# A change to a kernel

A Trainium2 kernel in Tile. Each change is traced through the code before it is run; then its result is given, and at the end why.

## The inputs

From the reference program:

~~~python
D_MODEL = 1024
BATCH = 1
SEQ = 256
DEPTH = 2
DEC_BATCH = 8
DEC_SEQ = 4
PAST_LEN = 2048
PAGE_SIZE = 128
CHUNK = 64
BR_W = D_MODEL // 2
N_BRANCH = 3
M_HEADS = 4
M_HD = BR_W // M_HEADS
M_W = M_HEADS * M_HD
G_HEADS = 4
G_DK = BR_W // (2 * G_HEADS)
G_DV = BR_W // G_HEADS
G_KW = G_HEADS * G_DK
G_VW = G_HEADS * G_DV
G_RANK = 16
G_TAU = 16.0
S_HD = 64
S_HEADS = BR_W // S_HD
S_W = S_HEADS * S_HD
S_GROUPS = 2
S_HG = S_HEADS // S_GROUPS
S_STATE = 64
S_CONV = 4
S_XBC = S_W + 2 * S_GROUPS * S_STATE
P_HEADS = 8
P_NKEYS = 128
P_EXPERTS = P_NKEYS * P_NKEYS
P_QDIM = 256
P_HALF = P_QDIM // 2
P_TOPK = 16
P_BLOCK = 128
DN_ALPHA = (2.0 * DEPTH) ** 0.25
DN_BETA = (8.0 * DEPTH) ** -0.25
EPS = 1e-5
IN_SIZES = (M_W, M_W, M_W, M_W, M_HEADS, M_HEADS,
            G_KW, G_KW, G_VW, G_VW, G_RANK,
            S_W, S_XBC, S_HEADS,
            N_BRANCH * D_MODEL)
IN_W = sum(IN_SIZES)
kernel_name = 'hybrid_mlstm_gla_ssd_peer_step'
~~~

The reference program's inputs, by name, type and shape:

~~~text
x_prompt: float32 [1, 256, 1024]
x_sample: float32 [8, 4, 1024]
state_mlstm_C: float32 [2, 8, 4, 128, 128]
state_mlstm_n: float32 [2, 8, 4, 128]
state_mlstm_m: float32 [2, 8, 4]
state_gla_S: float32 [2, 8, 4, 64, 128]
state_ssm_h: float32 [2, 8, 8, 64, 64]
state_conv: float32 [2, 8, 3, 768]
w_in: float32 [2, 1024, 7968]
m_i_bias: float32 [2, 4]
m_f_bias: float32 [2, 4]
m_norm: float32 [2, 512]
g_a_up: float32 [2, 16, 256]
g_a_bias: float32 [2, 256]
g_norm: float32 [2, 512]
s_conv_w: float32 [2, 4, 768]
s_conv_b: float32 [2, 768]
s_dt_bias: float32 [2, 8]
s_A_log: float32 [2, 8]
s_D: float32 [2, 8]
s_norm: float32 [2, 512]
w_branch: float32 [2, 3, 512, 1024]
w_out: float32 [2, 1024, 1024]
ln1_g: float32 [2, 1024]
ln1_b: float32 [2, 1024]
p_wq: float32 [2, 1024, 2048]
p_keys: float32 [2, 8, 2, 128, 128]
p_u: float32 [2, 16384, 1024]
p_v: float32 [2, 16384, 1024]
ln2_g: float32 [2, 1024]
ln2_b: float32 [2, 1024]
~~~

## The kernel

This version passes the check below. Parts that the changes do not touch are left out, as marked.

~~~python
import math
from contextlib import ExitStack
import concourse.bass as bass
import concourse.tile as tile
from concourse import mybir
F32 = mybir.dt.float32
F32R = mybir.dt.float32r
BF16 = mybir.dt.bfloat16
F16 = mybir.dt.float16
I32 = mybir.dt.int32
I16 = mybir.dt.int16
U8 = mybir.dt.uint8
U32 = mybir.dt.uint32
AF = mybir.ActivationFunctionType
OP = mybir.AluOpType
AX = mybir.AxisListType
PSUM = bass.MemoryType.PSUM
DEPTH = 2
T = 288
TP = 256
SEGS = ((0, 128), (128, 128), (256, 32))
NEG = -1.0e30
ALPHA = (2.0 * DEPTH) ** 0.25
EPS = 1e-5
J1 = 100
NGATE = 12
NW2 = 12
NROW = 8
NS2 = 4
NST = 6
NRAW, NHI = 3, 4
SIGP = 3
STEPS = 80
SIGM = 4
SIGS = 6
START = 12
TINY = 3
NO = 2
NG = 8
NB = 16
NGB = 4
XPRE = (3, 7)
PEX = 6
RU = (0.25, 0.5, 1.05)
GS = 2.0 ** 15
RATE = (24, 30, 18, 6, 24, 14, 12)
PC = {}
# ... lines 48 to 50 left out
    PC[_name] = _n
    _n += _w
NPC = _n
C_SMALL, C_XBC, C_MQ, C_MK, C_MV, C_GQK, C_GV, C_SZ, C_MO, C_GR, C_GATE = 0, 1, 7, 11, 15, 19, 23, 27, 31, 35, 39
BRANCHES = (2, 0, 1)
def bc(ap, shape):
    return ap.to_broadcast(shape)
class Kernel:
    def __init__(self, tc, I, O, stop=None, dbg=None):
        self.tc, self.nc, self.I, self.O, self.stop, self.dbg = tc, tc.nc, I, O, stop, dbg
        nc = self.nc
        self.pe, self.ve, self.ac, self.gp, self.sy = nc.tensor, nc.vector, nc.scalar, nc.gpsimd, nc.sync
    def dump(self, name, ap):
        if self.dbg is not None and name in self.dbg:
            self.sy.dma_start(self.dbg[name], ap)
    def ps_pj(self, name):
        return self.psum.tile([128, 512], F32, tag="pj", name=name, bufs=2)
    def ps_rc(self, name):
        return self.psum.tile([128, 512], F32, tag="rc", name=name, bufs=6)
    def build(self):
        tc = self.tc
        with ExitStack() as ctx:
            self.manual = ctx.enter_context(ExitStack())
            self.cpool = ctx.enter_context(tc.tile_pool(name="const", bufs=1))
            self.stream = ctx.enter_context(tc.tile_pool(name="stream", bufs=2))
            self.keep = ctx.enter_context(tc.tile_pool(name="keep", bufs=1))
            self.psum = ctx.enter_context(tc.tile_pool(name="psum", bufs=1, space=PSUM))
            with tc.tile_pool(name="ctmp", bufs=1) as self.ctmp:
                self.constants()
            self.xT = self.keep.tile([128, 8, T], F32, name="xT")
            self.operands()
            for L in range(DEPTH):
                self.L = L
                self.layer()
                if self.stop is not None and self.stop[1] == L:
                    return
            for k in range(8):
                self.sy.dma_start(self.O["y"][:, k], self.xT[:, k])
    def operands(self):
        self.xh = self.keep.tile([128, 8, T], F32R, tag="xh", name="xh")
        self.xl = self.keep.tile([128, 8, T], F32R, tag="xl", name="xl")
    def constants(self):
        ve, gp = self.ve, self.gp
        def const(shape, dt, name):
            t = self.cpool.tile(shape, dt, name=name)
            setattr(self, name, t)
            return t
        def temp(shape, dt, name):
            return self.ctmp.tile(shape, dt, name=name)
        jp = temp([128, 128], I32, "jp")
        gp.iota(jp, pattern=[[1, 128]], base=0, channel_multiplier=-1)
        ident = const([128, 128], F32, "ident")
        ve.tensor_scalar(ident, jp, 0.0, None, op0=OP.is_equal)
        negm = const([128, 128], F32, "negm")
        ve.tensor_scalar(negm, jp, 0.0, NEG, op0=OP.is_lt, op1=OP.mult)
# ... lines 106 to 119 left out
    def constants2(self):
        ve, gp, ident, negm = self.ve, self.gp, self.ident, self.negm
        def temp(shape, dt, name):
            return self.mx.tile(shape, dt, tag="w5", name=name, bufs=8)
        tj = temp([128, 128], I32, "tj")
        gp.iota(tj, pattern=[[1, 128]], base=0, channel_multiplier=0)
        si = temp([128, 1], I32, "si")
        gp.iota(si, pattern=[[0, 1]], base=0, channel_multiplier=1)
# ... lines 128 to 131 left out
        ve.tensor_scalar(ts, si, 31, None, op0=OP.bitwise_and)
        ve.tensor_scalar(ts, ts, 2, None, op0=OP.logical_shift_right)
# ... lines 134 to 136 left out
        ve.tensor_scalar(ti, tj, 2, None, op0=OP.logical_shift_right)
        ve.tensor_scalar(ta, ti, tf, NEG, op0=OP.not_equal, op1=OP.mult)
# ... lines 139 to 144 left out
        ve.tensor_scalar(aident, ident, ALPHA, None, op0=OP.mult)
        sel32 = self.sel32
        ve.tensor_copy(tf, si)
        ve.tensor_scalar(ta, tj, tf, None, op0=OP.subtract)
        ve.tensor_copy(ti, ta)
        ve.tensor_scalar(ti, ti, 31, None, op0=OP.bitwise_and)
# ... lines 151 to 161 left out
    def constants3(self):
        gp, mx = self.gp, self.mx
        rm = self.rm = mx.tile([128, T], F32, tag="rm", name="rm")
        gp.memset(rm, 1.0)
        rb = self.rb = mx.tile([4, T], F32, tag="rb", name="rb")
# ... lines 167 to 170 left out
        selg = self.selg = mx.tile([8, 4, 128], F32, tag="selg", name="selg")
        for g in range(2):
            gp.tensor_copy(selg[:, :, g * 64:(g + 1) * 64],
                           bc(self.ident[:8, 4 * g:4 * g + 4].unsqueeze(2), [8, 4, 64]))
    def split(self, r, hi, lo, eng=None):
        self.ac.activation(hi, r, AF.Copy)
        (eng or self.ve).tensor_tensor(lo, r, hi.bitcast(F32), op=OP.subtract)
    def load(self, src):
        r = self.stream.tile([128, 8, 128], F32, tag="raw", name="raw", bufs=NRAW)
        self.sy.dma_start(r, src)
        return r
    def hilo(self, r, half, eng=None):
        p = self.stream.tile([128, 8, 128], F32R, tag="hl", name="hl", bufs=NHI)
        hi, lo = p[:, :4], p[:, 4:]
        self.split(r[:, 4 * half:4 * half + 4], hi, lo, eng)
        return hi, lo
    def whole(self, r, eng=None):
        hi, lo = (self.stream.tile([128, 8, 128], F32R, tag="hl", name="hl", bufs=NHI) for _ in range(2))
        self.split(r, hi, lo, eng)
        return hi, lo
    def prefetch(self, srcs, n):
        self.ahead = [(self.load(src), [None, None]) for src in srcs]
        for r, parts in self.ahead[:n]:
            parts[:] = [self.hilo(r, h) for h in range(2)]
    def presplit(self, half):
        r, parts = self.ahead[0]
        parts[half] = self.hilo(r, half, self.gp)
    def weights(self, src, eng=None):
        r, parts = self.ahead.pop(0) if self.ahead else (self.load(src), [None, None])
        if not any(parts):
            hi, lo = self.whole(r, eng)
            return [hi[:, k] for k in range(8)], [lo[:, k] for k in range(8)]
        parts = [parts[i] or self.hilo(r, i) for i in range(2)]
        return [[parts[k // 4][i][:, k % 4] for k in range(8)] for i in range(2)]
    def proj(self, src, name, n=T, eng=None):
        wh, wl = self.weights(src, eng)
        ps = self.ps_pj(name)[:, :n]
        for k in range(8):
            self.pe.matmul(ps, wh[k], self.xh[:, k, :n], start=(k == 0), stop=False)
            self.pe.matmul(ps, wh[k], self.xl[:, k, :n], start=False, stop=False)
        for k in range(8):
            self.pe.matmul(ps, wl[k], self.xh[:, k, :n], start=False, stop=(k == 7))
        return ps
    def pc(self, name, i=0, lo=0, hi=128):
        return self.par[lo:hi, PC[name] + i:PC[name] + i + 1]
    def layer(self):
        tc, L, I = self.tc, self.L, self.I
# ... lines 218 to 224 left out
        self.par = self.pars[L]
        with tc.tile_pool(name="mix", bufs=1) as self.mx:
# ... lines 227 to 233 left out
    def params(self, L):
        if L == 0:
            self.pars = {}
        self.pars[L] = self.keep.tile([128, NPC], F32, tag="par", name="par", bufs=2)
        self.gp.dma_start(self.pars[L], self.I["par"][L])
    def add(self, src, operands, dones):
        self.jobs += [(src, operands[i], dones[i]) for i in range(2)]
    def add_x(self, src, xh, xl, done):
        self.add(src, [[(xh[:, 4 * i + k], xl[:, 4 * i + k]) for k in range(4)] for i in range(2)], (None, done))
    def add_z(self, j, done):
        self.add_x(self.I["win"][self.L, j], self.xh, self.xl, done)
    def feed(self):
# ... lines 246 to 251 left out
        ps = None
        while True:
# ... lines 254 to 264 left out
            if first:
                ps = self.ps_pj("pz")[:, :T]
            for m, (xh, xl) in enumerate(operands):
                last = m == 3 and done is not None
                self.pe.matmul(ps, hi[:, m], xh, start=(first and m == 0), stop=False)
                yield 1
                self.pe.matmul(ps, hi[:, m], xl, start=False, stop=False)
                yield 1
                self.pe.matmul(ps, lo[:, m], xh, start=False, stop=last)
                if last:
                    done(ps)
                    ps = None
# ... lines 277 to 279 left out
            self.fed = k // 2
    def leave(self):
        self.ahead = [(self.raws[i], [self.parts.get(2 * i + h) for h in range(2)])
                      for i in sorted(self.raws) if i >= self.last]
    def pump(self, n):
        for _ in range(n):
            if next(self.feeder) == 0:
                return False
        return True
    def until(self, job):
        while not (job() if callable(job) else self.fed >= job):
            assert self.pump(1)
    def all_gates(self, n):
        return all((n, o) in self.gates for o in range(8))
    def exp_ln(self):
        self.ac.add_instruction(mybir.InstLoadActFuncSet(name=self.nc.get_next_instruction_name(), act_func_set_id=6))
    def z4(self, name, dt=F32, tag=None):
        return self.mx.tile([128, 4, T], dt, tag=tag or name, name=name)
    def w2(self, name, n=128):
        if n == 128:
            return self.mx.tile([128, 512], F32, tag="w2", name=name, bufs=NW2)
        return self.mx.tile([128, 128], F32, tag="w5", name=name, bufs=8)
    def stack(self, name, x, width, left):
        t = self.mx.tile([128, 512], F32R, tag="w2", name=name, bufs=NW2)[:, :width]
        self.ac.activation(t[0:32], x, AF.Copy)
        i, j = (32, 64) if left else (64, 32)
        self.ac.activation(t[j:j + 32], x, AF.Copy)
        self.ve.tensor_tensor(t[i:i + 32], x, t[0:32].bitcast(F32), op=OP.subtract)
        return t
    def masked(self, t, h, bh):
        vm = self.mx.tile([128, 512], F32R, tag="w2", name="vm", bufs=NW2).rearrange("p (b d) -> p b d", d=128)
        for b in range(4):
            self.ac.activation(vm[:96, b], t[:96, h * 128:(h + 1) * 128].bitcast(F32), AF.Copy,
                               scale=self.bm8[:96, 4 * bh + b:4 * bh + b + 1])
        return vm
    def st2(self, name, shape, src):
        t = self.mx.tile(shape, F32, tag="st2", name=name, bufs=NST)
        self.sy.dma_start(t, src)
        return t
    def row(self, name, p):
        return self.mx.tile([p, T], F32, tag="row", name=name, bufs=NROW)
    def mixers(self):
        ve, ac, pe, L, I, mx = self.ve, self.ac, self.pe, self.L, self.I, self.mx
        self.jobs, self.fed = [], 0
        self.feeder = self.feed()
        NXP = 3 + TP + 56
        xp = []
        for half in range(2):
            t = mx.tile([128, 3, NXP], F32, tag=f"mixed{half}", name=f"xp{half}")
# ... lines 329 to 331 left out
        cst = mx.tile([128, 6, 8, 3], F32, tag="cst", name="cst")
        self.gp.dma_start(cst, I["conv"][L])
        self.constants3()
        self.xs = [mx.tile([128, T], F32, tag="xs", name="xs", bufs=5) for _ in range(4)]
        self.bcs = mx.tile([128, 2, T], F32, tag="bc", name="bcs")
# ... lines 337 to 339 left out
        self.ss = mx.tile([128, 4, T], F32, tag="sg4", name="ss", bufs=3)
# ... lines 341 to 344 left out
        for base, dst, scale in ((C_MQ, self.q, 128 ** -0.5), (C_MK, self.k, 1.0), (C_MV, self.v, 1.0)):
            for h in range(4):
                self.add_z(base + h, lambda ps, d=dst[:, h], s=scale: ac.activation(d, ps, AF.Copy, scale=s))
        self.gqk, self.gv = self.z4("gqk"), self.z4("gv")
# ... lines 349 to 354 left out
        self.so = mx.tile([128, 4, T], F32, tag="sg4", name="so", bufs=3)
# ... lines 356 to 387 left out
    def add_gates(self, i, j):
        for i in range(i, j):
            n, o = divmod(i, 8)
            def done(ps, n=n, o=o):
                g = self.gates[n, o] = self.mx.tile([128, T], F32, tag="gate", name="gate", bufs=NGATE)
                self.gate(ps, g)
            done.n = n
            self.add_z(C_GATE + i, done)
    def gate(self, ps, dst, kind=None):
        self.ac.activation(dst, ps, AF.Sigmoid if self.sig else AF.Copy)
        if not self.sig:
            self.raw_gates.append((dst, kind))
    def gate_r(self, ps, i):
        if i == 0:
            self.sr = self.mx.tile([128, 4, T], F32, tag="sg4", name="sr", bufs=3)
        self.ac.activation(self.sr[:, i], ps, AF.Copy)
        self.sr_done = i == 3
    def sigmoids(self, n, kinds=(None, "so")):
        while any(k in kinds for _, k in self.raw_gates):
            i = [k in kinds for _, k in self.raw_gates].index(True)
            g, _ = self.raw_gates.pop(i)
            self.ac.activation(g, g, AF.Sigmoid)
            self.pump(n)
# ... lines 411 to 423 left out
    def mix(self, ps, n, o):
        ve, mo, g = self.ve, self.mixed[o // 4][:, o % 4], self.gates[n, o]
        if n == 0:
            ve.tensor_tensor(mo, ps, g, op=OP.mult)
        else:
            ve.tensor_tensor(g, ps, g, op=OP.mult)
            ve.tensor_tensor(mo, mo, g, op=OP.add)
        if n == 2:
            self.dump(f"mixed{self.L}_{o}", mo)
            for i in [o - 1] * (o > 0) + [7] * (o == 7):
                self.split(self.mixed[i // 4][:, i % 4], self.mh[:, i], self.ml[:, i])
    def rows(self, ps):
        ve, ac = self.ve, self.ac
        z0 = self.row("z0", 128)
        ac.activation(z0, ps, AF.Identity, bias=self.pc("zb"))
        u0 = self.row("u0", 128)
        ac.activation(u0, z0, AF.Abs)
        ac.activation(u0, u0, AF.Exp, scale=-1.0)
        ac.activation(u0, u0, AF.Ln, bias=1.0)
# ... lines 443 to 450 left out
    def convolve(self, ps, c):
        ve, ac = self.ve, self.ac
# ... lines 453 to 455 left out
        NO = TP + 56
# ... lines 457 to 462 left out
        def late():
            ex = self.w2("cvx")[:, :NO]
            ac.activation(ex, cv, AF.Sigmoid)
            x = self.xs[c] if c < 4 else self.bcs[:, c - 4]
            ve.tensor_tensor(x[:, :TP], cv[:, :TP], ex[:, :TP], op=OP.mult)
            s = lambda a: a[:, TP:].rearrange("p (b r) -> p b r", r=7)[:, :, 3:7]
            ve.tensor_tensor(x[:, TP:].rearrange("p (b r) -> p b r", r=4), s(cv), s(ex), op=OP.mult)
        self.late = late
    def ssd(self):
        ve, ac, gp, pe, L, I, O, mx = self.ve, self.ac, self.gp, self.pe, self.L, self.I, self.O, self.mx
        act4, act2, dt = self.xs, self.bcs, self.dt
        if self.dbg:
            for i in range(4):
                self.dump(f"act{L}_{i}", act4[i])
        acol = mx.tile([8, 1], F32, tag="acol", name="acol")
        ac.activation(acol, self.pc("alog", 0, 0, 8), AF.Exp)
        rs = mx.tile([128, T], F32, tag="rs", name="rs", bufs=2)
        ve.memset(rs, 0.0)
        ve.tensor_copy(rs[0:8], dt)
        da = self.row("da", 8)
        ve.tensor_scalar(da, dt, acol, -1.0, op0=OP.mult, op1=OP.mult)
        lam = self.row("lam", 8)
        ve.tensor_tensor_scan(lam, self.rm[:8], da, 0.0, op0=OP.mult, op1=OP.add)
        ve.tensor_scalar(rs[32:40], lam, -1.0, None, op0=OP.mult)
        dl = self.row("dl", 8)
        for c0, c in ((0, 128), (TP, 4)):
            c1 = TP if c0 == 0 else T
            v = lam[:, c0:c1].rearrange("p (n t) -> p n t", t=c)
            ve.tensor_tensor(dl[:, c0:c1].rearrange("p (n t) -> p n t", t=c),
                             bc(v[:, :, c - 1:c], [8, (c1 - c0) // c, c]), v, op=OP.subtract)
        ac.activation(rs[64:72], dl, AF.Exp)
        hP = mx.tile([128, 4, 64], F32, tag="hP", name="hP")
        ys = act4
        self.pump(START)
        yield 1
        for sg, (c0, n) in enumerate(SEGS):
            cols = slice(c0, c0 + n)
            smp = sg == 2
            if sg == 1:
                cso = mx.tile([128, 6, 9, 3], F32, tag="cso", name="cso")
# ... lines 503 to 513 left out
            col = mx.tile([128, 128], F32, tag="col", name="col", bufs=3)
# ... lines 515 to 522 left out
            if smp:
                bt = [mx.tile([32, 4, 128], F32, tag="st2", name="bt", bufs=NST) for _ in range(2)]
# ... lines 525 to 527 left out
            else:
                bt = mx.tile([128, 128], F32, tag="bt", name="bt", bufs=2)
# ... lines 530 to 643 left out
        hi, lo = self.z4("bsh", F32R), []
        for i in range(4):
            lo.append(mx.tile([128, T], F32R, tag="xs", name="bsl", bufs=5))
# ... lines 647 to 651 left out
    def mlstm(self):
        ve, ac, gp, pe, L, I, O, mx = self.ve, self.ac, self.gp, self.pe, self.L, self.I, self.O, self.mx
        q, k, v = self.q, self.k, self.v
        nS = mx.tile([128, 4, 8], F32, tag="nS", name="nS")
        gp.dma_start(nS, I["n"][L])
        mS = mx.tile([4, 8], F32, tag="mS", name="mS")
# ... lines 658 to 662 left out
        ve.tensor_tensor(c, li, b, op=OP.subtract)
        rs = mx.tile([128, T], F32, tag="rs", name="rs", bufs=2)
        ve.memset(rs, 0.0)
        ve.tensor_copy(rs[0:4], c)
        M = lf
        ve.tensor_tensor_scan(M, self.rb, c, 0.0, op0=OP.add, op1=OP.max)
        mp = mx.tile([4, 10], F32, tag="mp", name="mp")
# ... lines 670 to 678 left out
        ve.tensor_tensor(m, b, M, op=OP.add)
        ex = mx.tile([4, 2 * T + 10], F32, tag="ex", name="ex")
# ... lines 681 to 691 left out
        mo = mx.tile([4, 9], F32, tag="mo", name="mo")
# ... lines 693 to 701 left out
        ec = mx.tile([128, 4, 10], F32, tag="ec", name="ec")
        ac.activation(ec, pec, AF.Copy)
        CP = mx.tile([128, 4, 128], F32, tag="CP", name="CP")
        nP = mx.tile([128, 4], F32, tag="nP", name="nP")
        hm = q
        for sg, (c0, n) in enumerate(SEGS):
# ... lines 708 to 712 left out
            if smp:
                CS = {}
                def load(u):
                    h, bh = divmod(u, 2)
                    CS[u] = self.st2("CS", [128, 4, 128], I["C"][L][:, h, 4 * bh:4 * bh + 4])
                def mask(u):
                    h, bh = divmod(u, 2)
                    return self.masked(vst, h, bh)
# ... lines 721 to 724 left out
            col = mx.tile([128, 128], F32, tag="col", name="col", bufs=3)
# ... lines 726 to 743 left out
            if smp:
                vm = mask(0)
                wgm = mx.tile([32, 4, 8], F32, tag="wgm", name="wgm")
# ... lines 747 to 803 left out
            if smp:
                yield 1
                for u in range(8):
# ... lines 807 to 809 left out
                    S = CS[u]
# ... lines 811 to 866 left out
        hi, lo = self.z4("bmh", F32R, "mk"), self.z4("bml", F32R, "mv")
# ... lines 868 to 887 left out
    def gla(self):
        ve, ac, gp, pe, L, I, O, mx = self.ve, self.ac, self.gp, self.pe, self.L, self.I, self.O, self.mx
        gau = mx.tile([16, 256], F32, tag="gau", name="gau")
        gp.dma_start(gau, I["gau"][L])
        s2 = lambda name: mx.tile([128, 2, T], F32, tag="s2", name=name, bufs=NS2)
# ... lines 893 to 906 left out
        TAU = 1.0 / 16.0
        q, k = qk[:, 0:2], qk[:, 2:4]
        att = [self.w2(f"att{s}").rearrange("p (h t) -> p h t", t=128) for s in range(2)]
        att.append(mx.tile([32, 4, 32], F32, tag="att2", name="att2"))
        def scores(lhs, rhs, sg):
            c0, n = SEGS[sg]
            pa = [self.ps_rc(f"pa{h2}")[:, :2 * n].rearrange("p (h t) -> p h t", t=n) for h2 in range(2)]
            for h in range(4):
                r, hp = slice(64 * (h % 2), 64 * (h % 2) + 64), h // 2
                pe.matmul(pa[h % 2][:n, hp], lhs[r, hp, c0:c0 + n], rhs[r, hp, c0:c0 + n], start=True, stop=True)
            return pa
# ... lines 918 to 923 left out
        def decayed(l):
            B = 1 << l
            nt = T if l < 2 else TP
            X = s2("X")
# ... lines 928 to 939 left out
        for l in range(7):
# ... lines 941 to 943 left out
            else:
                QE = s2("QE")
                ac.activation(QE, lam, AF.Exp, scale=TAU)
                ends = mx.tile([128, 2, 10], F32, tag="ends", name="ends")
                ve.tensor_copy(ends[:, :, 0:2], lam[:, :, 127:TP:128])
                ve.tensor_copy(ends[:, :, 2:], lam[:, :, TP + 3::4])
                KE = lam
                for c0, c1, n, e in ((0, TP, 128, ends[:, :, 0:2]), (TP, T, 4, ends[:, :, 2:])):
                    a = lambda x: x[:, :, c0:c1].rearrange("p h (n t) -> p h n t", t=n)
                    ve.tensor_tensor(a(KE), bc(e.unsqueeze(3), [128, 2, (c1 - c0) // n, n]), a(lam), op=OP.subtract)
                ac.activation(KE, KE, AF.Exp, scale=TAU)
                el = mx.tile([128, 2, 8], F32, tag="el", name="el")
                ve.tensor_copy(el, QE[:, :, TP + 3::4])
                elc = mx.tile([128, 2], F32, tag="elc", name="elc")
                ve.tensor_copy(elc, QE[:, :, TP - 1])
                ve.tensor_tensor(QE, QE, q, op=OP.mult)
                QS = mx.tile([128, 2, 2, 32], F32, tag="QS", name="QS")
# ... lines 961 to 963 left out
            yield 1
            for sg, (c0, n) in enumerate(SEGS):
                if c0 < nt:
                    pa = scores(X, X, sg)
                    for h2 in range(2):
                        ve.copy_predicated(att[sg][:n, h2::2], bc(self.masks[:n, None, l, :n], [n, 2, n]), pa[h2][:n])
        yield 1
        SP = mx.tile([128, 2, 128], F32, tag="SP", name="SP")
        hg = v
        for sg, (c0, n) in enumerate(SEGS):
# ... lines 974 to 976 left out
            if smp:
                SS = {}
                def load(u):
                    hp, bh = divmod(u, 2)
                    SS[u] = self.st2("SS", [128, 4, 128], I["S"][L][:, hp, 4 * bh:4 * bh + 4])
                def mask(h, bh):
                    return self.masked(vst, h, bh)
# ... lines 984 to 988 left out
            vt = self.w2("vt")
            ac.activation(vt[:n], pv[:n], AF.Copy)
            pk = self.ps_rc("pk")
            for hp in range(2):
                pe.transpose(pk[:n, hp * 128:(hp + 1) * 128], KE[:, hp, cols], self.ident)
            kt = self.w2("kt")
            ac.activation(kt[:n, :256], pk[:n, :256], AF.Copy)
            if smp:
                kst = self.stack("kst", pk[:32, :256], 256, True)
                own = self.w2("own")[:, :256].rearrange("p (g k) -> p g k", k=128)
                gp.memset(own, 0.0)
                kz = mx.tile([128, 2, 2, 128], F32R, tag="w2", name="kz", bufs=NW2)
# ... lines 1001 to 1018 left out
            if smp:
                for u in range(4):
# ... lines 1021 to 1023 left out
                    S = SS[u]
# ... lines 1025 to 1065 left out
        hi, lo = self.z4("bgh", F32R, "gqk"), self.z4("bgl", F32R, "mq")
        for i in range(6):
# ... lines 1068 to 1072 left out
            if i > 1:
                ve.tensor_tensor(lo[:, i - 2], hg[:, i - 2], hi[:, i - 2].bitcast(F32), op=OP.subtract)
            yield 1
        self.sigmoids(SIGM)
        self.until(lambda: self.all_gates(2))
        self.mh = self.keep.tile([128, 8, T], F32R, tag="xh", name="mh")
        self.ml = self.keep.tile([128, 8, T], F32R, tag="xl", name="ml")
        self.branch(2, hi, [lo[:, i] for i in range(4)])
        self.ending()
    def silu(self, ps, dst):
        if self.late:
            self.late()
            self.late = None
        ex = self.row("sx", 128)
        self.ac.activation(ex, ps, AF.Sigmoid)
        self.ve.tensor_tensor(dst, ps, ex, op=OP.mult)
    def rsqrt(self, dst, x, count, temp, n=128, between=()):
        ve, ac = self.ve, self.ac
        v, q = temp(), temp()
        ac.activation(dst, x, AF.Ln, bias=self.epsc[:n, 0:1], scale=1.0 / count)
        ac.activation(dst, dst, AF.Exp, scale=-0.5, bias=self.lnhalf[:n, 0:1])
        ve.tensor_scalar(v, x, -1.0 / count, -EPS, op0=OP.mult, op1=OP.add)
        for f in between:
            f()
        ac.activation(q, dst, AF.Square, scale=2.0)
        ve.tensor_tensor(v, v, q, op=OP.mult)
        ve.scalar_tensor_tensor(dst, v, 3.0, dst, op0=OP.add, op1=OP.mult)
    def ending(self):
        ve, gp, L, I, xT = self.ve, self.gp, self.L, self.I, self.xT
        self.psum6 = self.row("psum6", 128)
        def out(ps, o):
            ve.scalar_tensor_tensor(xT[:, o], xT[:, o], ALPHA, ps, op0=OP.mult, op1=OP.add)
            self.ended = o == 7
            if 0 < o < 6:
                ve.tensor_tensor(self.psum6, xT[:, 0] if o == 1 else self.psum6, xT[:, o], op=OP.add)
        for o in range(8):
            self.add_x(I["wout"][L, o], self.mh, self.ml, lambda ps, o=o: out(ps, o))
        self.last = len(self.jobs) // 2
        for m in range(4):
            self.jobs += [(I["wq"][L, m], None, None)] * 2
    def merge(self):
        ve, ac, gp, pe, xT = self.ve, self.ac, self.gp, self.pe, self.xT
        self.until(self.last - 1)
        self.exp_ln()
        pm1 = self.ps_rc("pm1")[:, :T]
        pe.matmul(pm1, self.ones, self.psum6, start=True, stop=True)
        pvar, pm2 = self.ps_rc("pvar")[:, :T], self.ps_rc("pm2")[:, :T]
        sq = {}
        def centre(o):
            ve.scalar_tensor_tensor(xT[:, o], pm1, -1.0 / 768, xT[:, o], op0=OP.mult, op1=OP.add)
            sq[o] = self.w2("sqn")[:, :T]
            ac.activation(sq[o], xT[:, o], AF.Square)
        def add_up(o):
            pe.matmul(pvar, self.ones, sq[o], start=(o == 0), stop=(o == 7))
            if o > 5:
                pe.matmul(pm2, self.ones, xT[:, o], start=(o == 6), stop=(o == 7))
        self.pump(5)
        for o in range(7):
            centre(o)
            self.pump(2)
            if o > 1:
                add_up(o - 2)
        while not self.ended:
            self.pump(1)
        centre(7)
        for o in range(5, 8):
            add_up(o)
        m = self.row("mun", 128)
        ac.activation(m, pm2, AF.Copy, scale=1.0 / 1024)
        v = self.row("vn", 128)
        ac.activation(v, pm2, AF.Square, scale=1.0 / 1024)
        ve.scalar_tensor_tensor(v, pvar, 1.0 / 1024, v, op0=OP.mult, op1=OP.subtract)
        rstd = self.row("rsn", 128)
        for o in range(4, 8):
            gp.tensor_tensor(xT[:, o], xT[:, o], m, op=OP.subtract)
        self.rsqrt(rstd, v, 1, lambda: self.w2("nt")[:, :T], between=[
            lambda o=o: ve.tensor_tensor(xT[:, o], xT[:, o], m, op=OP.subtract) for o in range(4)])
        self.xh = self.keep.tile([128, 8, T], F32R, tag="xh", name="hh")
        self.xl = self.keep.tile([128, 8, T], F32R, tag="xl", name="hl")
        for o in range(9):
            if o < 8:
                ve.tensor_tensor(xT[:, o], xT[:, o], rstd, op=OP.mult)
                for y in (self.xh[:, o], xT[:, o]):
                    ac.activation(y, xT[:, o], AF.Identity, bias=self.pc("l1b", o), scale=self.pc("l1g", o))
            if o:
                ve.tensor_tensor(self.xl[:, o - 1], xT[:, o - 1], self.xh[:, o - 1].bitcast(F32), op=OP.subtract)
        self.leave()
        self.dump(f"h1{self.L}", xT)
    def peer(self):
        tc = self.tc
        with tc.tile_pool(name="pk", bufs=1) as self.pk:
            with tc.tile_pool(name="wa", bufs=1) as wa:
                self.WA = wa.tile([128, J1, TP], F32, name="WA")
                self.alloc_picks()
                self.jdone = self.tdone = 0
                with tc.tile_pool(name="tk", bufs=1) as self.tk:
                    due = 0.0
                    for self.phase in self.routing():
                        due += RU[self.phase]
                        if self.jdone < min(J1, int(due)):
                            self.u_tile()
                    self.phase = None
                with tc.tile_pool(name="wb", bufs=1) as wb:
                    self.WB = wb.tile([128, 128 - J1, TP], F32, name="WB")
                    with tc.tile_pool(name="gw", bufs=1) as self.gw:
                        j0 = self.jdone
                        while self.tdone < TP or self.jdone < 128:
                            if self.tdone < TP:
                                self.gate_weights()
                            while self.jdone < 128 and (self.jdone - j0) * TP < (128 - j0) * self.tdone:
                                self.u_tile()
                    with tc.tile_pool(name="ww", bufs=1) as self.ww:
                        self.manual.enter_context(tc.manual_schedule())
                        self.experts()
    def alloc_picks(self):
        pk = self.pk
        self.pd, self.pu, self.pg = (pk.tile([128, 2, TP], F16, name=n) for n in ("pd", "pu", "pg"))
        self.iota_lo = pk.tile([128, NB // 2, 16, 2], F16, name="iota_lo")
        self.iota_hi = pk.tile([128, NB // 2, 8, 2], F16, name="iota_hi")
        self.ve.tensor_copy(self.iota_lo, bc(self.iota16[:, None, :, None], [128, NB // 2, 16, 2]))
        self.ve.tensor_scalar(self.iota_hi, self.iota_lo[:, :, :8], 16.0, None, op0=OP.mult)
        self.se = pk.tile([128, 32], I32, name="se")
        self.sv = pk.tile([128, 32], I32, name="sv")
        self.sg = pk.tile([128, 32], F32, name="sg")
        self.sd = pk.tile([128, 32], F32, name="sd")
    def slot(self, j):
        return self.WA[:, j] if j < J1 else self.WB[:, j - J1]
    def routing(self):
        ve, ac, sy, pe, L, I, tk = self.ve, self.ac, self.sy, self.pe, self.L, self.I, self.tk
        val = [tk.tile([128, 8 if s < 2 else 2, 2, 16], F32, name=f"val{s}") for s in range(3)]
        idx = [tk.tile([128, 8 if s < 2 else 2, 2, 16], U32, name=f"idx{s}") for s in range(3)]
        def top16(src, n, v, i, w):
            ve.max(v[:, 0:8], src)
            ve.max_index(i[:, 0:8], v[:, 0:8], src)
            tmp = tk.tile([128, w], F32, tag="tmp", name="tmp", bufs=2)
            ve.match_replace(tmp, v[:, 0:8], src, -3.0e38)
            ve.max(v[:, 8:16], tmp)
            ve.max_index(i[:, 8:16], v[:, 8:16], tmp)
        pss = self.ps_rc("pss").rearrange("p (m k) -> p m k", k=128)
        for grp in range(2):
            qT = tk.tile([128, 8, T], F32, tag="qT", name="qT")
            keys = self.load(I["keys"][L, grp])
            for m in range(8):
                ac.activation(qT[:, m], self.proj(I["wq"][L, 8 * grp + m], "pq"), AF.Copy)
            banks = []
            for t in range(2):
                for half in range(2):
                    p = self.ps_rc("psc").rearrange("p (m k) -> p m k", k=128)
                    for m in range(4):
                        pe.matmul(p[:, m], qT[:, 4 * half + m, t * 128:(t + 1) * 128], keys[:, 4 * half + m],
                                  start=True, stop=True)
                    banks.append((t, half, p))
            for s2 in range(2):
                s = 2 * grp + s2
                for m in range(4):
                    pe.matmul(pss[32 * s:32 * s + 32, m], qT[:, 4 * s2 + m, TP:], keys[:, 4 * s2 + m],
                              start=True, stop=True)
            for t, half, p in banks:
                for m in range(4):
                    h, j = divmod(8 * grp + 4 * half + m, 2)
                    top16(p[:, m], 128, val[t][:, h, j], idx[t][:, h, j], 128)
                    yield 0
# ... lines 1235 to 1238 left out
        for s in range(3):
            H = 8 if s < 2 else 2
            v, ix = val[s], idx[s]
            cand = tk.tile([128, H, 80], F32, tag="cand", name="cand")
            s0, s1 = v[:, :, 0], v[:, :, 1]
            a0 = 0
            for g, (na, nbb) in enumerate(((1, 16), (1, 16), (2, 8), (4, 4), (8, 2))):
                ve.tensor_tensor(cand[:, :, 16 * g:16 * g + 16].rearrange("p h (a b) -> p h a b", b=nbb),
                                 bc(s0[:, :, a0:a0 + na].unsqueeze(3), [128, H, na, nbb]),
                                 bc(s1[:, :, None, 0:nbb], [128, H, na, nbb]), op=OP.add)
                a0 += na
            top = tk.tile([128, H, 16], F32, name=f"top{s}")
            pos = tk.tile([128, H, 16], U32, name=f"pos{s}")
# ... lines 1252 to 1255 left out
        for s in range(3):
            H, ix = 8 if s < 2 else 2, idx[s]
            (tops, pos), top = picks[s], tk.tile([128, H, 16], F32, tag="tope", name="tope")
            ve.tensor_tensor(top, tops, bc(tops[:, :, 0:1], [128, H, 16]), op=OP.subtract)
            ac.activation(top, top, AF.Exp)
            z = tk.tile([128, H], F32, tag="z", name="z")
# ... lines 1262 to 1267 left out
            it = lambda n: tk.tile([128, H, 16], I32, tag="it", name=n, bufs=5)
# ... lines 1269 to 1286 left out
            for w_, place in ((0, aq), (1, bq)):
                pf = tk.tile([128, H, 16], BF16, tag="pf", name="pf")
                ve.tensor_copy(pf, place)
                kf = tk.tile([128, H, 16], BF16, tag="kf", name="kf")
                ve.tensor_copy(kf, ix[:, :, w_])
                res = tk.tile([128, H, 16], F32, tag=f"res{w_}", name=f"res{w_}")
                for h0 in range(0, H, 2):
                    eq = tk.tile([128, 2, 16, 16], BF16, tag="eq", name="eq", bufs=2)
# ... lines 1295 to 1300 left out
            if s < 2:
                tt = slice(s * 128, (s + 1) * 128)
                keys = tk.tile([128, 2, 128], F32, tag="keys", name="keys")
                ki = tk.tile([128, 2, 128], I32, tag="ki", name="ki")
# ... lines 1305 to 1320 left out
    def u_tile(self):
        ac, j, t = self.ac, self.jdone, self.tdone
        self.jdone += 1
        ps = self.proj(self.I["ut"][self.L, j], "pu", TP, self.gp if self.phase in (0, 1) else None)
        w = self.slot(j)
        if t < TP:
            ac.activation(w[:, t:], ps[:, t:], AF.Gelu)
        if t:
            ge = self.gw.tile([128, TP], F32, tag="ge", name="ge", bufs=2)
            ac.activation(ge[:, :t], ps[:, :t], AF.Gelu)
            self.ve.tensor_tensor(w[:, :t], w[:, :t], ge[:, :t], op=OP.mult)
    def digits(self, t0):
        ve, gw = self.ve, self.gw
        tt = slice(t0, t0 + NB)
        n = NB // 2
        hi = gw.tile([128, 2, n, 8, 2], F16, tag="dhi", name="dhi")
        lo = gw.tile([128, n, 16, 2], F16, tag="dlo", name="dlo")
        ones = gw.tile([128, n, 16, 2], I16, tag="dones", name="dones")
        gd = gw.tile([128, n, 2, 8, 2], F16, tag="dgd", name="dgd")
# ... lines 1340 to 1348 left out
    def gate_weights(self):
        ve, ac, pe = self.ve, self.ac, self.pe
# ... lines 1351 to 1353 left out
        hi, lo, gd, ones = self.dig
        self.tdone += NG
        P = NG // 2
        oi = self.gw.tile([128, P, 8, 16, 2], F16, tag="oi", name="oi", bufs=NO)
        oj = self.gw.tile([128, P, 16, 16, 2], F16, tag="oj", name="oj", bufs=NO)
# ... lines 1359 to 1381 left out
    def experts(self):
        pe, I, L, pk = self.pe, self.I, self.L, self.pk
# ... lines 1384 to 1388 left out
        def part(j):
            wh = self.ww.tile([128, TP], F32R, tag="wh", name="wh", bufs=2)
            wl = self.ww.tile([128, TP], F32R, tag="wl", name="wl", bufs=2)
            self.split(self.slot(j), wh, wl)
            hi, lo = self.whole(self.load(I["v"][L, j].rearrange("p (a b) -> p a b", b=128)))
            return wh, wl, [[a[:, 4 * d:4 * d + 4].rearrange("p a b -> p (a b)") for a in (hi, lo)] for d in range(2)]
        def passes(t, d, wh, wl, x, order=(0, 1, 2), last=False):
            hf, lf = x[d]
            for n in order:
                lhs, rhs = ((wh, hf), (wl, hf), (wh, lf))[n]
                pe.matmul(acc[t][d], lhs[:, 128 * t:128 * t + 128], rhs, start=False, stop=last and n == 2,
                          skip_group_check=True)
# ... lines 1401 to 1409 left out
        for _ in work:
            pass
        w = [part(j) for j in (126, 127)]
        last = L == DEPTH - 1
# ... lines 1414 to 1431 left out
        ps = self.turned(y[0], 128)
# ... lines 1433 to 1438 left out
        ps = self.turned(y[1], 128)
# ... lines 1440 to 1445 left out
    def residual(self, acc, c0, n):
        for k in range(8):
            self.pe.matmul(acc[k // 4][:n, (k % 4) * 128:(k % 4) * 128 + 128], self.xT[:, k, c0:c0 + n], self.aident,
                           start=k % 4 == 0, stop=False, skip_group_check=True)
    def moment(self, acc, d, n):
        if d == 0:
            self.st = self.pk.tile([128, 2, 6], F32, tag="st", name="st", bufs=2)
        self.ve.bn_stats(self.st[:n, d], acc[d][:n])
    def moments(self, acc, n, first=0):
        for d in range(first, 2):
            self.moment(acc, d, n)
        mv = self.pk.tile([128, 2], F32, tag="mv", name="mv", bufs=2)
        self.ve.bn_aggr(mv[:n], self.st[:n])
        return self.st, mv
    def deviation(self, st, n, between=()):
        rs = self.pk.tile([128, 1], F32, tag="rs", name="rs", bufs=2)
        self.rsqrt(rs[:n], st[1][:n, 1:2], 1, lambda: self.pk.tile([128, 1], F32, tag="nt", name="nt", bufs=4)[:n],
                   n, between)
        return rs
    def normalise(self, y, acc, mv, rs, n):
        nb = self.pk.tile([128, 1], F32, tag="nt", name="nb", bufs=4)
        self.ve.scalar_tensor_tensor(nb[:n], mv[:n, 0:1], -1.0, rs[:n], op0=OP.mult, op1=OP.mult)
        self.ac.activation(y[:n, :512], acc[0][:n], AF.Identity, bias=nb[:n], scale=rs[:n])
        self.ve.tensor_scalar(y[:n, 512:], acc[1][:n], mv[:n, 0:1], rs[:n], op0=OP.subtract, op1=OP.mult)
    def turned(self, y, n):
        ps = []
        for d in range(4 if n > 32 else 2):
            p = (self.ps_pj if d < 2 else self.ps_rc)("pty")
            for i in range(2 if n > 32 else 4):
                c = d % 2 + 2 * i + d // 2 * 4
                ps.append((c, p[:, i * n:(i + 1) * n]))
                self.pe.transpose(ps[-1][1], y[:n, c * 128:(c + 1) * 128], self.ident[:n, :n])
        return [x for _, x in sorted(ps, key=lambda x: x[0])]
    def back_block(self, ps, c, k):
        if k % 2:
            self.ve.tensor_scalar(self.xT[:, k, c], ps[k], self.pc("l2g", k), self.pc("l2b", k), op0=OP.mult, op1=OP.add)
        else:
            self.ac.activation(self.xT[:, k, c], ps[k], AF.Identity, bias=self.pc("l2b", k), scale=self.pc("l2g", k))
    def back(self, ps, c0, n, odd):
        for k in range(odd, 8, 2):
            self.back_block(ps, slice(c0, c0 + n), k)
    def back_split(self, ps, c0, n):
        c = slice(c0, c0 + n)
        for k in range(9):
            if k < 8:
                self.back_block(ps, c, k)
                self.ac.activation(self.xh[:, k, c], self.xT[:, k, c], AF.Copy)
            if k:
                self.ve.tensor_tensor(self.xl[:, k - 1, c], self.xT[:, k - 1, c], self.xh[:, k - 1, c].bitcast(F32),
                                      op=OP.subtract)
    def next_parts(self, c0, n):
        c = slice(c0, c0 + n)
        for d in range(2):
            k = slice(4 * d, 4 * d + 4)
            self.ac.activation(self.xh[:, k, c], self.xT[:, k, c], AF.Copy)
            self.gp.tensor_tensor(self.xl[:, k, c], self.xT[:, k, c], self.xh[:, k, c].bitcast(F32), op=OP.subtract)
    def gather(self, g, src, ix, r):
        self.gp.indirect_dma_start(out=g, out_offset=None, in_=src,
                                   in_offset=bass.IndirectOffsetOnAxis(ap=ix[:, r:r + 1], axis=0))
    def sample_experts(self):
        ve, ac, pe, L, I, pk = self.ve, self.ac, self.pe, self.L, self.I, self.pk
        bufs = [self.keep.tile([128, 2, 1024], F32, tag="xh", name="gbuf"), self.ww.tile([128, 2, 1024], F32, name="gbuf2")]
        rows = lambda r: bufs[r // 2 % 2][:, r % 2]
        aux = self.keep.tile([128, 2, 1024], F32, tag="xl", name="aux")
# ... lines 1510 to 1529 left out
        ve.tensor_tensor(self.sd, self.sd, self.sg, op=OP.mult)
# ... lines 1531 to 1551 left out
        ps = self.turned(y, 32)
# ... lines 1553 to 1559 left out
def _layout(a):
# ... lines 1561 to 1578 left out
    big = np.concatenate([small, col["sxbc"], col["mq"], col["mk"], col["mv"], col["gq"], col["gk"], col["gv"],
                          col["sz"], col["mo"], col["gr"], *(col["gate"][:, :, 1024 * n:1024 * n + 1024] for n in BRANCHES)], 2)
    def tiles(m):
        n = m.shape[2] // 128
        return c(m.reshape(DEPTH, 8, 128, n, 128).transpose(0, 3, 2, 1, 4))
# ... lines 1584 to 1587 left out
    out["wq"] = tiles(a["p_wq"])
# ... lines 1589 to 1592 left out
    par = np.zeros((DEPTH, 128, NPC), w.dtype)
# ... lines 1594 to 1616 left out
_OUTS = {
# ... lines 1618 to 1623 left out
def _unlayout(o):
    import numpy as np
    c = np.ascontiguousarray
    y = o["y"].transpose(1, 0, 2).reshape(1024, T).T
    gS = lambda s, b: s.reshape(DEPTH, 2, 64, 2, b, 128).transpose(0, 4, 3, 1, 2, 5).reshape(DEPTH, b, 4, 64, 128)
    gh = lambda s, b: s.reshape(DEPTH, 2, 64, b, 4, 64).transpose(0, 3, 1, 4, 5, 2).reshape(DEPTH, b, 8, 64, 64)
    return tuple(c(t) for t in (
        y[:TP].reshape(1, TP, 1024), y[TP:].reshape(8, 4, 1024),
        o["pC"].transpose(0, 2, 3, 1)[:, None], o["pn"].transpose(0, 2, 1)[:, None], o["pm"].transpose(0, 2, 1),
        gS(o["pS"], 1), gh(o["ph"], 1), o["pconv"].transpose(0, 3, 2, 1).reshape(DEPTH, 1, 3, 768),
        o["sC"].transpose(0, 3, 2, 4, 1), o["sn"].transpose(0, 3, 2, 1), o["sm"].transpose(0, 2, 1),
        gS(o["sS"], 8), gh(o["sh"], 8), o["sconv"].transpose(0, 3, 4, 2, 1).reshape(DEPTH, 8, 3, 768)))
def kernel(**inputs):
# ... lines 1637 to 1641 left out
    feed, I, O = {}, {}, {}
    for name, a in arrays.items():
        feed["in_" + name] = a
        I[name] = nc.dram_tensor("in_" + name, a.shape, mybir.dt.from_np(a.dtype), kind="ExternalInput").ap()
    for name, shape in _OUTS.items():
        O[name] = nc.dram_tensor("out_" + name, shape, F32, kind="ExternalOutput").ap()
# ... lines 1648 to 1651 left out
TCARGS = dict(schedule_with_timeline_sim=True)
~~~

## The check

Each version is built for the chip and then run in the instruction-level simulator with its race detector on. The run must end, and the outputs must be finite and agree with the reference within bounds. A version can fail by a data race, a semaphore race, a deadlock, NaN or inf, wrong values, a read of memory that it has not written, or a refusal by the build. The simulator fills memory that was never written with NaN and refuses most reads of bytes that still belong to an earlier tile. Tile gives a tile its slot at its first write; tiles of one tag take their slots in the order in which the code first writes them, while other ready work may be reordered; a deadlock over slots is found when the kernel is built. The race detector takes semaphore waits and drains, with what follows from them, as order. Queue order serves between TensorE's matmuls and transposes, except in the row-tile case below; on another engine it does not order a compute instruction's write after an earlier compute instruction's read, whatever the distance. It also counts as data races, when nothing orders them, two engines on one PSUM bank and 32-partition quadrant, reads included; two matmuls from different row tiles of one tiling mode into one bank and quadrant; and two Pool instructions in which different Q7 cores both read or both write the same 16 partitions, the cores being counted from each operand's start partition. A wait on an engine's compute instruction covers its earlier compute instructions. Most reads of SBUF or PSUM bytes last written under another tensor's name are refused, padding included.

## Change 1, to the kernel above

~~~diff
--- before.py
+++ after.py
@@ -293,8 +293,8 @@
         return all((n, o) in self.gates for o in range(8))
     def exp_ln(self):
         self.ac.add_instruction(mybir.InstLoadActFuncSet(name=self.nc.get_next_instruction_name(), act_func_set_id=6))
-    def z4(self, name, dt=F32, tag=None):
-        return self.mx.tile([128, 4, T], dt, tag=tag or name, name=name)
+    def z4(self, name, dt=F32, tag=None, n=T):
+        return self.mx.tile([128, 4, T + 2], dt, tag=tag or name, name=name)[:, :, :n]
     def w2(self, name, n=128):
         if n == 128:
             return self.mx.tile([128, 512], F32, tag="w2", name=name, bufs=NW2)
@@ -1099,65 +1099,106 @@
         ve.scalar_tensor_tensor(dst, v, 3.0, dst, op0=OP.add, op1=OP.mult)
     def ending(self):
         ve, gp, L, I, xT = self.ve, self.gp, self.L, self.I, self.xT
-        self.psum6 = self.row("psum6", 128)
+        self.psum5 = self.row("psum5", 128)
         def out(ps, o):
             ve.scalar_tensor_tensor(xT[:, o], xT[:, o], ALPHA, ps, op0=OP.mult, op1=OP.add)
             self.ended = o == 7
-            if 0 < o < 6:
-                ve.tensor_tensor(self.psum6, xT[:, 0] if o == 1 else self.psum6, xT[:, o], op=OP.add)
+            if 0 < o < 5:
+                ve.tensor_tensor(self.psum5, xT[:, 0] if o == 1 else self.psum5, xT[:, o], op=OP.add)
         for o in range(8):
             self.add_x(I["wout"][L, o], self.mh, self.ml, lambda ps, o=o: out(ps, o))
         self.last = len(self.jobs) // 2
         for m in range(4):
             self.jobs += [(I["wq"][L, m], None, None)] * 2
     def merge(self):
-        ve, ac, gp, pe, xT = self.ve, self.ac, self.gp, self.pe, self.xT
-        self.until(self.last - 1)
+        ve, ac, pe, L, I, xT = self.ve, self.ac, self.pe, self.L, self.I, self.xT
+        ch = [self.z4(f"ch{d}", F32R, t, T + 2) for d, t in enumerate(("mk", "mv"))]
+        cl = [self.z4(f"cl{d}", F32R, t, T + 2) for d, t in enumerate(("bsh", "gv"))]
+        gb = self.par[:, PC["l1g"]:PC["l1g"] + 16].rearrange("p (w k) -> p k w", k=8)
+        for d in range(2):
+            self.split(gb[:, 4 * d:4 * d + 4], ch[d][:, :, T:], cl[d][:, :, T:])
+        first = self.last - 8
+        self.until(first + 5)
         self.exp_ln()
         pm1 = self.ps_rc("pm1")[:, :T]
-        pe.matmul(pm1, self.ones, self.psum6, start=True, stop=True)
+        pe.matmul(pm1, self.ones, self.psum5, start=True, stop=True)
         pvar, pm2 = self.ps_rc("pvar")[:, :T], self.ps_rc("pm2")[:, :T]
         sq = {}
         def centre(o):
-            ve.scalar_tensor_tensor(xT[:, o], pm1, -1.0 / 768, xT[:, o], op0=OP.mult, op1=OP.add)
+            ve.scalar_tensor_tensor(xT[:, o], pm1, -1.0 / 640, xT[:, o], op0=OP.mult, op1=OP.add)
             sq[o] = self.w2("sqn")[:, :T]
             ac.activation(sq[o], xT[:, o], AF.Square)
+            hi = ch[o // 4][:, o % 4, :T]
+            ac.activation(hi, xT[:, o], AF.Copy, scale=self.pc("l1g", o))
+            ve.scalar_tensor_tensor(cl[o // 4][:, o % 4, :T], xT[:, o], self.pc("l1g", o), hi.bitcast(F32),
+                                    op0=OP.mult, op1=OP.subtract)
         def add_up(o):
             pe.matmul(pvar, self.ones, sq[o], start=(o == 0), stop=(o == 7))
-            if o > 5:
-                pe.matmul(pm2, self.ones, xT[:, o], start=(o == 6), stop=(o == 7))
+            if o > 4:
+                pe.matmul(pm2, self.ones, xT[:, o], start=(o == 5), stop=(o == 7))
         self.pump(5)
         for o in range(7):
+            self.until(first + o + 1)
             centre(o)
-            self.pump(2)
+            self.pump(4)
             if o > 1:
                 add_up(o - 2)
         while not self.ended:
             self.pump(1)
         centre(7)
-        for o in range(5, 8):
-            add_up(o)
-        m = self.row("mun", 128)
+        self.leave()
+        self.early = []
+        def tiles(ms, between={}):
+            w = [self.weights(I["wq"][L, m]) for m in ms]
+            ps = [self.ps_rc("pq")[:, :T + 2] for _ in w]
+            self.early += ps
+            for k in range(8):
+                for (wh, wl), p in zip(w, ps):
+                    hi, lo = ch[k // 4][:, k % 4], cl[k // 4][:, k % 4]
+                    pe.matmul(p, wh[k], hi, start=(k == 0), stop=False)
+                    pe.matmul(p, wh[k], lo, start=False, stop=False)
+                    pe.matmul(p, wl[k], hi, start=False, stop=(k == 7))
+                if k in between:
+                    add_up(between[k])
+        tiles((0, 1), {0: 5, 1: 6, 2: 7})
+        m = self.keep.tile([128, T], F32, name="mun", tag="mun")
+        v = self.row("vn", 128)
+        rstd = self.keep.tile([128, T], F32, name="rsn", tag="rsn")
+        self.early_norm = m, rstd
+        ac.activation(v, pm2, AF.Square, scale=1.0 / 1024)
         ac.activation(m, pm2, AF.Copy, scale=1.0 / 1024)
-        v = self.row("vn", 128)
-        ac.activation(v, pm2, AF.Square, scale=1.0 / 1024)
         ve.scalar_tensor_tensor(v, pvar, 1.0 / 1024, v, op0=OP.mult, op1=OP.subtract)
-        rstd = self.row("rsn", 128)
-        for o in range(4, 8):
-            gp.tensor_tensor(xT[:, o], xT[:, o], m, op=OP.subtract)
-        self.rsqrt(rstd, v, 1, lambda: self.w2("nt")[:, :T], between=[
-            lambda o=o: ve.tensor_tensor(xT[:, o], xT[:, o], m, op=OP.subtract) for o in range(4)])
+        def off_mean(o):
+            ve.tensor_tensor(xT[:, o], xT[:, o], m, op=OP.subtract)
+        self.rsqrt(rstd, v, 1, lambda: self.w2("nt")[:, :T], between=[lambda o=o: off_mean(o) for o in range(5)])
+        for j in (2, 3):
+            tiles((j,))
         self.xh = self.keep.tile([128, 8, T], F32R, tag="xh", name="hh")
         self.xl = self.keep.tile([128, 8, T], F32R, tag="xl", name="hl")
-        for o in range(9):
+        for o in range(10):
             if o < 8:
+                if o > 4:
+                    off_mean(o)
                 ve.tensor_tensor(xT[:, o], xT[:, o], rstd, op=OP.mult)
-                for y in (self.xh[:, o], xT[:, o]):
-                    ac.activation(y, xT[:, o], AF.Identity, bias=self.pc("l1b", o), scale=self.pc("l1g", o))
-            if o:
-                ve.tensor_tensor(self.xl[:, o - 1], xT[:, o - 1], self.xh[:, o - 1].bitcast(F32), op=OP.subtract)
-        self.leave()
+                ac.activation(self.xh[:, o], xT[:, o], AF.Identity, bias=self.pc("l1b", o), scale=self.pc("l1g", o))
+            if 0 < o < 9:
+                g, b = self.pc("l1g", o - 1), self.pc("l1b", o - 1)
+                if o > 5:
+                    ac.activation(xT[:, o - 1], xT[:, o - 1], AF.Identity, bias=b, scale=g)
+                else:
+                    ve.tensor_scalar(xT[:, o - 1], xT[:, o - 1], g, b, op0=OP.mult, op1=OP.add)
+            if o > 1:
+                ve.tensor_tensor(self.xl[:, o - 2], xT[:, o - 2], self.xh[:, o - 2].bitcast(F32), op=OP.subtract)
         self.dump(f"h1{self.L}", xT)
+    def finish_early(self, q, j):
+        ps, (m, rstd) = self.early[j], self.early_norm
+        c = self.tk.tile([128, 2], F32, tag="egb", name="egb", bufs=2)
+        self.ac.activation(c, ps[:, T:T + 2], AF.Copy)
+        t = self.tk.tile([128, T], F32, tag="eq4", name="eq4", bufs=2)
+        self.ve.tensor_scalar(t, m, c[:, 0:1], None, op0=OP.mult)
+        self.ve.tensor_tensor(t, ps[:, :T], t, op=OP.subtract)
+        self.ve.tensor_tensor(t, t, rstd, op=OP.mult)
+        self.ac.activation(q, t, AF.Identity, bias=c[:, 1:2])
     def peer(self):
         tc = self.tc
         with tc.tile_pool(name="pk", bufs=1) as self.pk:
@@ -1213,7 +1254,10 @@
             qT = tk.tile([128, 8, T], F32, tag="qT", name="qT")
             keys = self.load(I["keys"][L, grp])
             for m in range(8):
-                ac.activation(qT[:, m], self.proj(I["wq"][L, 8 * grp + m], "pq"), AF.Copy)
+                if 8 * grp + m < len(self.early):
+                    self.finish_early(qT[:, m], m)
+                else:
+                    ac.activation(qT[:, m], self.proj(I["wq"][L, 8 * grp + m], "pq"), AF.Copy)
             banks = []
             for t in range(2):
                 for half in range(2):
~~~

### Trace

1. The hunks in order.
 - `z4` makes every tile `[128, 4, T + 2]` and returns a slice `[:, :, :n]`. Tags touched are at least mq, mk, mv, gqk, gv and bsh, all in the mix pool.
 - `ending` sums five blocks into `psum5` instead of six (tag row).
 - `merge` adds `ch`/`cl` on tags mk, mv, bsh and gv, waits at `first + 5`, scales by 1/640, starts pm2 at o == 5, calls `leave` earlier, and runs wq tiles 0..3 into four `ps_rc("pq")` banks. `mun` and `rsn` move from the row tag to two new tags of the keep pool.
 - `finish_early` is new and uses tk tags egb and eq4.
 - `routing` takes tiles m = 0..3 of group 0 from `self.early`.

2. Centring. `psum5` holds x0+x1 at o = 1, then adds o = 2, 3, 4, so it covers 5·128 = 640 rows. `-1.0 / 640` matches it. After centring, those 640 rows sum to zero, so `pm2` over o = 5, 6, 7 gives the whole sum, and `scale=1.0 / 1024` gives the mean. `add_up` runs for 0..4 in the loop (o - 2 for o = 2..6) and for 5, 6, 7 inside `tiles((0, 1), {0: 5, 1: 6, 2: 7})`. Start at 0 or 5 and stop at 7 are each met once.

3. Is xT[o] finished before `centre(o)`? `self.until(first + o + 1)` asks for wout job o to be counted. The `fed` update is partly left out. The old code used `last - 1` and then waited on `ended`, which fits a count of finished jobs: o = 0..6 at `first + 7`. Under that reading `first + 5` covers o = 0..4, which is what `psum5` needs. This closes on the printed usage.

4. The algebra of the early projection. With c0 = Wᵀg and c1 = Wᵀb, the wanted value is rstd·(Wᵀ(g·x) − m·c0) + c1. `gb` is `[128, 8, 2]` after the rearrange (w = 0 gain, w = 1 bias, if l1b follows l1g; the name table is left out). `split(... ch[d][:, :, T:], cl[d][:, :, T:])` writes columns 288 and 289. `finish_early` computes m·c0, ps − t, t·rstd, then adds `c[:, 1:2]`. The order and signs agree.

5. Are all 290 columns written under the new name before the matmul? `centre` writes `[:, o % 4, :T]` of `ch` and `cl` for o = 0..7, and the two splits write the last two columns. `tiles` follows `centre(7)`. The operand is 290 columns of F32R into a 512-column bank, within the PSUM bank limit in the Trainium skill's "PSUM — Partial Sum Buffer". No unwritten column remains.

6. Slots of mk, mv and bsh. `bmh`, `bml` and `bsh` are operands of earlier branch jobs, whose matmuls are traced before `merge`. A release depends on all accessors, and those matmuls do not need `ch`. `gv` is last read as `hg` in gla. `bgh` (gqk) and `bgl` (mq), still needed by branch 2, are not taken. No cycle appears.

7. PSUM slots, six of tag rc. The order is pm1, pvar, pq0, pq1, pm2, pq2 (six), then pq3, which needs pm1; the last reader of pm1 is `centre(7)`, already issued. In routing, `finish_early` drains pq0..pq3 before the four psc banks and pss need slots. Projections 4..7 use tag pj. TensorE interleaves groups in separate banks, so no `first_mm` clears another group's bits.

8. Stream slots. `tiles((0, 1))` holds two weights, which is four hl tiles, equal to `NHI = 4`. `tiles((2,))` waits for their release by matmuls already issued. For raw, `ahead` gives tiles in order m = 0, 1, 2..., and any further load waits for a slot freed by the split of tile 0. This is free of a wait cycle.

9. Space. The two keep tags add 2·288·4 = 2304 bytes per partition, live through the whole kernel. Nothing is taken from the row tag, whose eight buffers stay. Is there room while the mix pool is open? Bytes per partition before the change, with 32-byte padding:
 - w2 12·2048 = 24576, w5 4096, st2 6·2048 = 12288, row 8·1152 = 9216: 50176.
 - gate 13824, sg4 13824, xs 5760, bc 2304: 85888.
 - six z4 tags of 4608: 113536. mixed0 and mixed1, which hold four blocks of T: 122752. s2 4·2304: 131968.
 - cst 576, cso 672, rm 1152, rb 1152, selg 2048: 137568.
 - rs 2304, col 1536, CP 2048, nP 32, SP 1024, hP 1024: 145536.
 - ec 160, ex 2368, bt 1024, gau 1024, att2 512, ends 96, el 64, elc 32, QS 512, wgm 128: 151456.
 - nS 128, mS 32, mp 64, mo 64, acol 32: 151776.

 Outside that pool: xT, xh, xl 3·9216 = 27648; raw 3·4096 and hl 4·4096 = 28672. The sum is 208096.

10. The limit. The Trainium skill, in "SBUF — State Buffer", gives 224 KiB less 16 KiB of descriptor scratch, about 208 KiB or 212992 bytes. That leaves 4896 for constants, `par` and unseen tiles. `ident` and `negm` are printed at 512 each. `ones` (the stationary operand summing over 128 partitions to 128 outputs) and `aident` (from `ident`) are 512 each, making 2048. `masks` is indexed by l = 0..6 and up to 128 columns, at least 896 bytes at one byte an element: 2944. `sel32`, `bm8`, the two small columns and two `par` buffers (at least 32 norm columns each) come on top. The passing kernel thus stands near 212000, just under the limit, which agrees with its passing.

11. After the change the same sum grows by 2304 and by 8·(4640 − 4608) = 256, `mixed0` and `mixed1` counted, or 2560 in all. 208096 + 2560 + 2944 = 213600, already above 212992 by 608 bytes before `sel32`, `par` and any unseen tile. The line that adds it is `m = self.keep.tile([128, T], F32, name="mun", tag="mun")` with its twin `rsn`.

12. Cross-check in the peer phase: WA and WB 131072, keep 27648, stream 28672, printed pk about 4700, printed gw 16384 (oi 4096, oj 8192, ge 2048, four digit tiles 2048). That is about 208500 before constants. With 2304 more and 2944 of constants it is about 213700, also over. Egb and eq4 sit in tk, where WB does not exist yet, and matter less.

13. Weighing. The arithmetic, the operand legality, the PSUM slots and the stream slots closed. The space did not close in either phase: two new permanent tiles go into a kernel with only some hundreds of bytes left, and no tag shrinks. The doubt lies in the exact usable limit and in the left-out constants. The forecast is a refusal at build for lack of SBUF space, met before anything runs.

Verdict before the run: the build refuses it (chance of passing: 22 in 100).

### Result

The version was refused by the build.

~~~text
ValueError: Not enough space for pool "mix" with 148.46875 kb per partition, max_allocated=0 in MemoryType.SB. There was 146.59375 kb per partition left
  Pool allocated at kernel.py:226
  line 1693, in kernel: Kernel(tc, I, O).build()
  line 72, in build: with ExitStack() as ctx:
~~~

## Trying a fix

Steps 9 and 11: the keep tiles `mun` and `rsn` take 2.25 kb, so mix, 148.46875 kb, misses 146.59375 kb by 1.875. The repair must shed that, yet carry mean and `rstd` past mix. Banks `pm2` and `pvar` can.

~~~diff
--- before.py
+++ after.py
@@ -1162,8 +1162,8 @@
                     add_up(between[k])
         tiles((0, 1), {0: 5, 1: 6, 2: 7})
-        m = self.keep.tile([128, T], F32, name="mun", tag="mun")
+        m = self.row("mun", 128)
         v = self.row("vn", 128)
-        rstd = self.keep.tile([128, T], F32, name="rsn", tag="rsn")
-        self.early_norm = m, rstd
+        rstd = self.row("rsn", 128)
+        self.early_norm = pm2, pvar
         ac.activation(v, pm2, AF.Square, scale=1.0 / 1024)
         ac.activation(m, pm2, AF.Copy, scale=1.0 / 1024)
@@ -1172,4 +1172,5 @@
             ve.tensor_tensor(xT[:, o], xT[:, o], m, op=OP.subtract)
         self.rsqrt(rstd, v, 1, lambda: self.w2("nt")[:, :T], between=[lambda o=o: off_mean(o) for o in range(5)])
+        ac.activation(pvar, rstd, AF.Copy)
         for j in (2, 3):
             tiles((j,))
@@ -1196,5 +1197,5 @@
         self.ac.activation(c, ps[:, T:T + 2], AF.Copy)
         t = self.tk.tile([128, T], F32, tag="eq4", name="eq4", bufs=2)
-        self.ve.tensor_scalar(t, m, c[:, 0:1], None, op0=OP.mult)
+        self.ve.tensor_scalar(t, m, c[:, 0:1], 1.0 / 1024, op0=OP.mult, op1=OP.mult)
         self.ve.tensor_tensor(t, ps[:, :T], t, op=OP.subtract)
         self.ve.tensor_tensor(t, t, rstd, op=OP.mult)
~~~

Removing 2304 bytes from keep leaves 148.84375 kb for mix, 0.375 above its request; the eight row buffers stay. `pvar`, `pm2` and pq0 to pq3 fill all six rc banks until `finish_early` reads them, before psc needs any. Each Vector instruction reads one PSUM tensor. Risks are a left-out rc user between merge and routing, a tk overflow from `eq4`, or an unrelated slot wait that the refusal hid. Chance of passing: 77 in 100.

The patched version passed the check.

The patch passed the simulator check; it was not run on a chip. It cures the fault: the 2304 bytes leave keep, while the early projections and the widened `z4` stay. It gives up early release of the banks of `pm2` and `pvar`, which now last until `finish_early`, and adds one copy. That `eq4` fits in tk and that no left-out rc user blocks are borne out only together, by this one pass.

## Why change 1 failed

The rule comes from the message: a pool's whole size must fit in what the open pools leave. By the message's two sizes, less the growth counted from the tags, the version before the change had 640 bytes spare. Its `mun` and `rsn` used the row tag, whose buffers were already counted in the mix pool and which closed with it. The wider `z4`, 256 bytes over eight tags, would fit alone; the keep pair alone would be 1664 short.

On a chip. The build refuses this version, so no program exists and nothing reaches a chip.

The trace in hindsight. The forecast was right. Step 9 decided it, by counting the two keep tiles as live while mix is open; steps 10 and 11 added the limit and the growth. The recount of step 9 gives 151776, and 152032 with the 256 of step 11, which is the pool's request. Step 11's 608 was a lower bound before unseen constants; the true shortfall is 1920. Step 13's "some hundreds of bytes left" was 640 by count. Step 10 rested on guessed sizes for `ones` and `masks` and on an approximate limit; the message settles that the room was short. Step 3 rested on the left-out counting of `fed`, step 4 on the left-out name table; the pass of the patched version, which keeps both, bears them out. Step 12's second overflow, in the peer phase, was not reached; the patched version drops the 2304 bytes behind it.

To carry over. When a change moves tiles from a reused tag of a short-lived pool to new tags of a pool open all through the kernel, add their bytes to every phase's sum, padding and widened tags included, before looking at data flow.
